# A change to a kernel

A Trainium2 kernel in Tile. Each change is traced through the code before it is run; then its result is given, and at the end why.

## The inputs

From the reference program:

~~~python
D_MODEL = 1024
BATCH = 1
SEQ = 2048
DEPTH = 2
D_MIX = D_MODEL
DN_HEADS = 4
DN_DK = 128
DN_DV = 128
DN_CONV = 4
DN_CHUNK = 64
DN_WIDTH = DN_HEADS * DN_DV
DN_KEY_WIDTH = DN_HEADS * DN_DK
GLA_HEADS = 4
GLA_DK = 64
GLA_DV = 128
GLA_GATE_RANK = 16
GLA_TAU = 16.0
GLA_CHUNK = 16
GLA_WIDTH = GLA_HEADS * GLA_DV
GLA_KEY_WIDTH = GLA_HEADS * GLA_DK
IN_SIZES = (DN_KEY_WIDTH, DN_KEY_WIDTH, DN_WIDTH,
            DN_WIDTH,
            DN_HEADS, DN_HEADS,
            GLA_KEY_WIDTH, GLA_KEY_WIDTH, GLA_WIDTH,
            GLA_WIDTH,
            GLA_GATE_RANK)
D_IN_PROJ = 3 * 512 + 512 + 4 + 4 + 256 + 256 + 512 + 512 + 16
DEEPNORM_ALPHA = (2.0 * DEPTH) ** 0.25
DEEPNORM_BETA = (8.0 * DEPTH) ** -0.25
NORM_EPS = 1e-6
kernel_name = "hymba_style_gdn_gla_deepnorm"
_drawn_inputs = setup_inputs
def setup_inputs(seed: int = 0) -> dict:
    key = jax.random.key(seed)
    ks = jax.random.split(key, 12)
    f32 = jnp.float32
    x = jax.random.normal(ks[0], (BATCH, SEQ, D_MODEL), f32)
    col_scale = jnp.concatenate([
        jnp.ones((2 * DN_KEY_WIDTH,), f32),
        jnp.full((DN_WIDTH,), DEEPNORM_BETA, f32),
        jnp.ones((DN_WIDTH + 2 * DN_HEADS + 2 * GLA_KEY_WIDTH,), f32),
        jnp.full((GLA_WIDTH,), DEEPNORM_BETA, f32),
        jnp.ones((GLA_WIDTH + GLA_GATE_RANK,), f32)])
    w_in = jax.random.normal(ks[1], (DEPTH, D_MODEL, D_IN_PROJ), f32) * (D_MODEL ** -0.5) * col_scale
    conv_w = jax.random.normal(ks[2], (DEPTH, DN_CONV, DN_KEY_WIDTH * 2 + DN_WIDTH), f32) * (DN_CONV ** -0.5)
    dn_a_log = jnp.log(jax.random.uniform(ks[3], (DEPTH, DN_HEADS), f32, 1.0, 16.0))
    dt = jnp.exp(jax.random.uniform(ks[4], (DEPTH, DN_HEADS), f32, math.log(1e-3), math.log(1e-1)))
    dn_dt_bias = dt + jnp.log(-jnp.expm1(-dt))
    gla_gate_w2 = jax.random.normal(ks[5], (DEPTH, GLA_GATE_RANK, GLA_KEY_WIDTH), f32) * (GLA_GATE_RANK ** -0.5)
    gla_gate_b = 0.1 * jax.random.normal(ks[6], (DEPTH, GLA_KEY_WIDTH), f32)
    dn_norm_g = 1.0 + 0.02 * jax.random.normal(ks[7], (DEPTH, DN_DV), f32)
    gla_norm_g = 1.0 + 0.02 * jax.random.normal(ks[8], (DEPTH, GLA_DV), f32)
    w_out = jax.random.normal(ks[9], (DEPTH, D_MIX, D_MODEL), f32) * (D_MIX ** -0.5) * DEEPNORM_BETA
    ln_g = 1.0 + 0.02 * jax.random.normal(ks[10], (DEPTH, D_MODEL), f32)
    ln_b = 0.02 * jax.random.normal(ks[11], (DEPTH, D_MODEL), f32)
    return {"x": x, "w_in": w_in, "conv_w": conv_w, "dn_a_log": dn_a_log,
            "dn_dt_bias": dn_dt_bias, "gla_gate_w2": gla_gate_w2, "gla_gate_b": gla_gate_b,
            "dn_norm_g": dn_norm_g, "gla_norm_g": gla_norm_g, "w_out": w_out,
            "ln_g": ln_g, "ln_b": ln_b}
def setup_inputs(seed=0):
    import zlib
    import numpy as np
    out = dict(_drawn_inputs(seed))
    spreads = {}
    factors = {'gla_gate_b': 5.837, 'dn_norm_g': 8.0, 'gla_norm_g': 8.0}
    for name, (base, spread) in spreads.items():
        noise = np.random.default_rng([zlib.crc32(name.encode()), seed]).standard_normal(out[name].shape)
        drawn = base * np.exp(spread * noise) if base else spread * noise
        out[name] = __import__('jax').numpy.asarray(drawn.astype(out[name].dtype))
    for name, factor in factors.items():
        out[name] = (out[name] * factor).astype(out[name].dtype)
    return out
~~~

## The kernel

This version passes the check below.

~~~python
import math
from contextlib import ExitStack
from functools import partial
import concourse.bass as bass
import concourse.tile as tile
from concourse import mybir
from concourse._compat import with_exitstack
F32 = mybir.dt.float32
F32R = mybir.dt.float32r
U8 = mybir.dt.uint8
AF = mybir.ActivationFunctionType
ALU = mybir.AluOpType
AX = mybir.AxisListType
PSUM = bass.MemoryType.PSUM
DRAM = bass.MemoryType.DRAM
P = 128
D = 1024
KT = D // P
BLK = 512
NC = BLK // P
HALF = 1024
NB = HALF // BLK
NCH = HALF // P
EPS = 1e-6
TAU = 16.0
Q0, K0, V0, Z0, B0, GQ0, GK0, GV0, GZ0, GR0 = 0, 512, 1024, 1536, 2048, 2056, 2312, 2568, 3080, 3592
SLOTS = {"xt": 4, "wh": 3, "wl": 3, "wr": 2, "oT": 10, "kT": 3, "kd": 3, "dec": 2, "U": 2, "Nn": 2, "lf": 2, "g4": 4,
         "qT": 2, "vb": 2, "raw": 2, "y": 3, "o": 2, "cc": 4, "ncc": 2, "sk": 2, "rk": 4, "sqq": 2, "ssd": 2, "rsd": 2,
         "ssq": 2, "rs": 2, "edec": 2, "bst": 2, "bmv": 2, "rst": 2, "nb": 2, "U32": 2}
BANKS = {"pj": 2, "tr": 3, "ch": 2, "mg": 1}
LEVELS_BLOCK = (64, 32, 16)
LEVELS_MASK = (8, 4, 2, 1)
@with_exitstack
def hymba_trunk(ctx: ExitStack, tc, x, w_in, conv_w, dn_a_log, dn_dt_bias, gla_gate_w2, gla_gate_b,
                dn_norm_g, gla_norm_g, w_out, ln_g, ln_b, out):
    nc = tc.nc
    depth = w_in.shape[0]
    seq = x.shape[1]
    n_half = seq // HALF
    alpha = (2.0 * 2) ** 0.25
    cp = ctx.enter_context(tc.tile_pool(name="cp", bufs=1))
    sb = ctx.enter_context(tc.tile_pool(name="sb", bufs=2))
    ps = ctx.enter_context(tc.tile_pool(name="ps", bufs=2, space=PSUM))
    dr = ctx.enter_context(tc.tile_pool(name="dr", bufs=2, space=DRAM))
    uid = [0]
    def T(shape, tag, dt=F32):
        uid[0] += 1
        return sb.tile(shape, dt, tag=tag, name=f"{tag}_{uid[0]}", bufs=SLOTS.get(tag, 1))
    def PS(shape, tag):
        uid[0] += 1
        return ps.tile(shape, F32, tag=tag, name=f"{tag}_{uid[0]}", bufs=BANKS[tag])
    def C(shape, name, dt=F32):
        return cp.tile(shape, dt, tag=name, name=name)
    def small(w, tag):
        return T([P, w], tag)
    ident = C([P, P], "ident")
    tri = C([P, P], "tri")
    strict = C([P, P], "strict")
    ones = C([P, P], "ones")
    nc.gpsimd.memset(ones, 1.0)
    nc.gpsimd.affine_select(out=ident, in_=ones, pattern=[[1, P]], base=0, channel_multiplier=-1,
                            compare_op=ALU.is_equal, fill=0.0)
    nc.gpsimd.affine_select(out=tri, in_=ones, pattern=[[1, P]], base=0, channel_multiplier=-1,
                            compare_op=ALU.is_ge, fill=0.0)
    nc.gpsimd.affine_select(out=strict, in_=ones, pattern=[[-1, P]], base=0, channel_multiplier=1,
                            compare_op=ALU.is_gt, fill=0.0)
    mhalf = C([P, 8], "mhalf")
    nc.gpsimd.memset(mhalf, -0.5)
    phalf = C([P, 8], "phalf")
    nc.gpsimd.memset(phalf, 0.5)
    m0 = C([P, P], "m0")
    nc.gpsimd.tensor_copy(m0, ident)
    nc.gpsimd.memset(m0[0:64, 64:128], 1.0)
    for r in (0, 64):
        nc.gpsimd.memset(m0[r:r + 32, r + 32:r + 64], 1.0)
    for r in (0, 32, 64, 96):
        nc.gpsimd.memset(m0[r:r + 16, r + 16:r + 32], 1.0)
    lmask = {}
    for s in LEVELS_MASK:
        n = 64 // s
        t1 = T([P, 64], "tmp")
        nc.gpsimd.affine_select(out=t1.rearrange("p (n s) -> p n s", s=s),
                                in_=ones[:, 0:64].rearrange("p (n s) -> p n s", s=s),
                                pattern=[[-2 * s, n], [0, s]], base=0, channel_multiplier=1,
                                compare_op=ALU.is_ge, fill=0.0)
        nc.gpsimd.affine_select(out=t1.rearrange("p (n s) -> p n s", s=s),
                                in_=t1.rearrange("p (n s) -> p n s", s=s),
                                pattern=[[2 * s, n], [0, s]], base=s - 1, channel_multiplier=-1,
                                compare_op=ALU.is_ge, fill=0.0)
        m = C([P, 64], f"lm{s}", U8)
        nc.gpsimd.tensor_copy(m, t1)
        lmask[s] = m
    oh8 = C([P, 8], "oh8")
    nc.gpsimd.affine_select(out=oh8, in_=ones[:, 0:8], pattern=[[-16, 8]], base=0, channel_multiplier=1,
                            compare_op=ALU.is_ge, fill=0.0)
    nc.gpsimd.affine_select(out=oh8, in_=oh8, pattern=[[16, 8]], base=15, channel_multiplier=-1,
                            compare_op=ALU.is_ge, fill=0.0)
    bd4 = C([P, 4], "bd4")
    nc.gpsimd.affine_select(out=bd4, in_=ones[:, 0:4], pattern=[[-32, 4]], base=0, channel_multiplier=1,
                            compare_op=ALU.is_ge, fill=0.0)
    nc.gpsimd.affine_select(out=bd4, in_=bd4, pattern=[[32, 4]], base=31, channel_multiplier=-1,
                            compare_op=ALU.is_ge, fill=0.0)
    tinit = C([P, 4, 32], "tinit")
    nc.gpsimd.memset(tinit, 0.0)
    for r in range(4):
        nc.vector.tensor_copy(tinit[:, r, :].rearrange("p (g r) -> p g r", r=4)[:, :, r], oh8)
    halo = C([P, 12, 3], "halo")
    qpad = [C([P, NC, 2, 64], f"qpad{i}") for i in range(2)]
    for t in qpad:
        nc.gpsimd.memset(t, 0.0)
    cw = C([P, 48], "cw")
    cwh = C([P, 48], "cwh")
    gd = C([P, 1], "gd")
    gg = C([P, 1], "gg")
    w2b = C([17, 256], "w2b")
    dtb = C([P, 4], "dtb")
    nega = C([P, 4], "nega")
    def bc(ap, n):
        return ap.unsqueeze(2).to_broadcast([ap.shape[0], ap.shape[1], n])
    def load_w(src, n_k, width_parts, k0=0):
        raw = T([P, n_k, sum(w for _, w in width_parts)], "wr")
        o = 0
        for c0, w in width_parts:
            nc.sync.dma_start(raw[:, :, o:o + w],
                              src[k0 * P:(k0 + n_k) * P, c0:c0 + w].rearrange("(k p) c -> p k c", p=P))
            o += w
        hi = T([P, n_k, o], "wh", F32R)
        nc.scalar.copy(hi, raw)
        lo = T([P, n_k, o], "wl", F32R)
        nc.vector.tensor_tensor(out=lo, in0=raw, in1=hi.bitcast(F32), op=ALU.subtract)
        return hi, lo
    def load_group(l, c0):
        return load_w(w_in[l], KT, [(c0, P)])
    later, anchor, tables = [], [], []
    def issue_after(ins, prev):
        tc.add_manual_dep(ins.ins, prev.ins.name,
                          mybir.DependencyInfo(mybir.DependencyClass.NoSync, mybir.DependencyReason.DATA),
                          reason="order")
    def run_later():
        while later:
            later.pop(0)()
    def proj_group(w, xtb):
        hi, lo = w
        xh, xl = xtb
        acc = PS([P, BLK], "pj")
        for k in range(KT):
            nc.tensor.matmul(acc, hi[:, k, :], xh[:, k, :], start=(k == 0), stop=False)
            nc.tensor.matmul(acc, hi[:, k, :], xl[:, k, :], start=False, stop=False)
        for k in range(KT):
            nc.tensor.matmul(acc, lo[:, k, :], xh[:, k, :], start=False, stop=(k == KT - 1))
        return acc
    def load_row(src, t):
        row = T([P, D], "g4")
        nc.sync.dma_start(row, src[t:t + P, :])
        return row
    def prep_xt(rows):
        hi = T([P, KT, BLK], "xt", F32R)
        lo = T([P, KT, BLK], "xt", F32R)
        for c in range(NC):
            row = rows[c]
            for kk in range(0, KT, 4):
                pt = PS([P, 4, P], "tr")
                for j in range(4):
                    nc.tensor.transpose(pt[:, j, :], row[:, (kk + j) * P:(kk + j + 1) * P], ident)
                h = hi[:, kk:kk + 4, c * P:(c + 1) * P]
                nc.scalar.copy(h, pt)
                nc.vector.tensor_tensor(out=lo[:, kk:kk + 4, c * P:(c + 1) * P], in0=pt,
                                        in1=h.bitcast(F32), op=ALU.subtract)
        return hi, lo
    def layer_params(l):
        nc.gpsimd.memset(halo, 0.0)
        cwr = T([48, P], "Tb")
        nc.sync.dma_start(cwr, conv_w[l].rearrange("k (g p) -> (k g) p", p=P))
        pt = PS([P, 48], "tr")
        nc.tensor.transpose(pt, cwr, ident[:48, :48])
        nc.vector.tensor_copy(cw, pt)
        nc.vector.tensor_scalar(out=cwh, in0=cw, scalar1=0.5, scalar2=None, op0=ALU.mult)
        nc.sync.dma_start(gd, dn_norm_g[l].rearrange("(p o) -> p o", o=1))
        nc.sync.dma_start(gg, gla_norm_g[l].rearrange("(p o) -> p o", o=1))
        nc.sync.dma_start(w2b[0:16, :], gla_gate_w2[l])
        nc.sync.dma_start(w2b[16:17, :], gla_gate_b[l].rearrange("(o e) -> o e", o=1))
        nc.sync.dma_start(dtb, dn_dt_bias[l].partition_broadcast(P))
        nc.sync.dma_start(nega, dn_a_log[l].partition_broadcast(P))
        nc.scalar.activation(nega, nega, AF.Exp)
        nc.vector.tensor_scalar(out=nega, in0=nega, scalar1=-1.0, scalar2=None, op0=ALU.mult)
    def load_v(l, p, with_small, between=lambda: None):
        parts = [(GV0 + 256 * p, 256)]
        if with_small:
            parts += [(B0, 8), (GR0, 16)]
        ws = []
        for k0, n in (((0, 3), (3, 3), (6, 2)) if with_small else ((0, 4), (4, 4))):
            h, lo = load_w(w_in[l], n, parts, k0)
            between()
            ws += [(h[:, i, :], lo[:, i, :]) for i in range(n)]
        return ws
    def proj_v(ws, xtb, b, sm):
        wd = ws[0][0].shape[-1]
        v = T([P, NC, 256], "g4")
        xh, xl = xtb
        for c in range(NC):
            acc = PS([P, BLK], "pj")[:, 0:wd]
            cs = slice(c * P, (c + 1) * P)
            for k in range(KT):
                nc.tensor.matmul(acc, xh[:, k, cs], ws[k][0], start=(k == 0), stop=False)
                nc.tensor.matmul(acc, xh[:, k, cs], ws[k][1], start=False, stop=False)
            for k in range(KT):
                nc.tensor.matmul(acc, xl[:, k, cs], ws[k][0], start=False, stop=(k == KT - 1))
            nc.scalar.copy(v[:, c, :], acc[:, 0:256])
            if wd > 256:
                nc.scalar.copy(sm[:, b * NC + c, :], acc[:, 256:280])
        return v
    def dn_gates(sm):
        W = NCH * 4
        v3 = lambda t: t.rearrange("p (c h) -> p c h", h=4)
        beta = small(W, "beta")
        tables.append(tc.keep_in_program_order(nc.scalar.preload_act_table_set("natural_log_exp_and_others")))
        issue_after(nc.scalar.activation(v3(beta), sm[:, :, 0:4], AF.Exp, scale=-1.0), tables[-1])
        nc.vector.tensor_scalar(out=beta, in0=beta, scalar1=1.0, scalar2=None, op0=ALU.add)
        nc.vector.reciprocal(beta, beta)
        g = small(W, "g")
        nc.vector.tensor_tensor(out=v3(g), in0=sm[:, :, 4:8],
                                in1=dtb.unsqueeze(1).to_broadcast([P, NCH, 4]), op=ALU.add)
        e = small(W, "ge")
        nc.scalar.activation(e, g, AF.Abs)
        nc.scalar.activation(e, e, AF.Exp, scale=-1.0)
        nc.scalar.activation(e, e, AF.Ln, bias=1.0)
        nc.vector.scalar_tensor_tensor(out=g, in0=g, scalar=0.0, in1=e, op0=ALU.max, op1=ALU.add)
        nc.vector.tensor_tensor(out=v3(g), in0=v3(g), in1=nega.unsqueeze(1).to_broadcast([P, NCH, 4]),
                                op=ALU.mult)
        pg = PS([P, 3, W], "ch")
        nc.tensor.matmul(pg[:, 0, :], tri, g, start=True, stop=True)
        nc.tensor.matmul(pg[:, 1, :], strict, g, start=True, stop=True)
        nc.tensor.matmul(pg[:, 2, :], ones, g, start=True, stop=True)
        eg = T([P, 4, W], "eg")
        nc.scalar.activation(eg[:, 0:3, :], pg, AF.Exp)
        nc.vector.tensor_scalar(out=eg[:, 3, :], in0=eg[:, 0, :], scalar1=-1.0, scalar2=None, op0=ALU.mult)
        gc = small(W, "gc")
        nc.vector.tensor_copy(gc, pg[:, 0, :])
        pr = PS([W, P], "ch")
        nc.tensor.matmul(pr, g, tri, start=True, stop=True)
        row = T([W, P], "Tb")
        nc.vector.tensor_copy(row, pr)
        grow = dr.tile([NCH, 4, P], F32, tag="gr", name=f"gr_{uid[0]}", bufs=2)
        nc.sync.dma_start(grow.rearrange("c h t -> (c h) t"), row)
        return (beta, eg), (gc, grow)
    def dn_decay(cums, n, decd):
        gc, grow = cums
        h, b = divmod(n, NB)
        d = T([P, NC, P], "dec")
        nc.sync.dma_start(d, grow[b * NC:(b + 1) * NC, h, :].unsqueeze(0).to_broadcast([P, NC, P]))
        for c in range(NC):
            i = (b * NC + c) * 4 + h
            r = nc.scalar.activation(d[:, c, :], d[:, c, :], AF.Relu, scale=-1.0, bias=gc[:, i:i + 1])
            if n == 0 and c == 0:
                issue_after(r, anchor[-1])
        nc.scalar.activation(d, d, AF.Exp, scale=-1.0)
        nc.gpsimd.affine_select(out=d, in_=d, pattern=[[0, NC], [1, P]], base=0, channel_multiplier=-1,
                                compare_op=ALU.is_ge, fill=0.0)
        nc.sync.dma_start(decd[n].rearrange("p (c t) -> p c t", c=NC), d)
    def gla_gates(sm, p, b):
        pt = PS([16, NC, P], "tr")
        for c in range(NC):
            nc.tensor.transpose(pt[:, c, :], sm[:, b * NC + c, 8:24], ident)
        grT = T([17, BLK], "y")
        nc.gpsimd.memset(grT, 1.0)
        nc.vector.tensor_copy(grT[0:16, :], pt.rearrange("p c t -> p (c t)"))
        pz = PS([P, BLK], "tr")
        nc.tensor.matmul(pz, w2b[:, p * P:(p + 1) * P], grT, start=True, stop=True)
        a = T([P, 515], "raw")[:, 0:BLK]
        nc.scalar.activation(a, pz, AF.Abs)
        issue_after(nc.scalar.activation(a, a, AF.Exp, scale=-1.0), tables[-1])
        nc.scalar.activation(a, a, AF.Ln, bias=1.0)
        nc.vector.scalar_tensor_tensor(out=a, in0=pz, scalar=0.0, in1=a, op0=ALU.min, op1=ALU.subtract)
        B = T([P, BLK], "lf")
        for c in range(NC):
            cs = slice(c * P, (c + 1) * P)
            nc.vector.tensor_tensor_scan(out=B[:, cs], data0=ones, data1=a[:, cs], initial=0.0,
                                         op0=ALU.mult, op1=ALU.add)
        return B
    def finish_head(o, gain):
        pt = PS([P, NC, P], "ch")
        for c in range(NC):
            tc.keep_in_program_order(nc.tensor.transpose(pt[:, c, :], o[:, c, :], ident))
        oT = T([P, BLK], "oT")
        nc.scalar.activation(oT, pt.rearrange("p c t -> p (c t)"), AF.Copy, scale=gain)
        return oT
    def gla_qk(pq, pk):
        qT = T([P, BLK], "qT")
        kT = T([P, BLK], "kT")
        nc.scalar.activation(qT, pq, AF.Copy, scale=0.125)
        nc.scalar.copy(kT, pk)
        return qT, kT
    def gla_block(p, qk, B, v, S):
        it = 1.0 / TAU
        qT, kT = qk
        B3 = B.rearrange("p (c t) -> p c t", c=NC)
        QE = T([P, BLK], "vb")
        EB = T([P, BLK], "y")
        anchor.append(nc.scalar.activation(EB, B, AF.Exp, scale=it))
        nc.vector.tensor_tensor(out=QE, in0=qT, in1=EB, op=ALU.mult)
        edec = small(NC, "edec")
        nc.vector.tensor_copy(edec, EB.rearrange("p (c t) -> p c t", c=NC)[:, :, P - 1])
        A = T([P, NC, 2, P], "g4")
        d0 = [PS([P, NC, P], "tr") for _ in range(2)]
        for h in range(2):
            r = slice(64 * h, 64 * h + 64)
            for c in range(NC):
                cs = slice(c * P, (c + 1) * P)
                nc.tensor.matmul(d0[h][:, c, :], kT[r, cs], qT[r, cs], start=True, stop=True)
        def level(s):
            n = BLK // (2 * s)
            w = T([P, 515], "raw")[:, 0:BLK]
            w3 = w.rearrange("p (n t) -> p n t", n=n)
            Bn = B.rearrange("p (n t) -> p n t", n=n)
            nc.vector.tensor_tensor(out=w3, in0=Bn, in1=Bn[:, :, s - 1:s].to_broadcast([P, n, 2 * s]),
                                    op=ALU.subtract)
            nc.scalar.activation(w3[:, :, 0:s], w3[:, :, 0:s], AF.Exp, scale=-it)
            nc.scalar.activation(w3[:, :, s:], w3[:, :, s:], AF.Exp, scale=it)
            lv = T([P, BLK], "y")
            l3 = lv.rearrange("p (n t) -> p n t", n=n)
            nc.vector.tensor_tensor(out=l3[:, :, 0:s], in0=w3[:, :, 0:s],
                                    in1=kT.rearrange("p (n t) -> p n t", n=n)[:, :, 0:s], op=ALU.mult)
            nc.vector.tensor_tensor(out=l3[:, :, s:], in0=w3[:, :, s:],
                                    in1=qT.rearrange("p (n t) -> p n t", n=n)[:, :, s:], op=ALU.mult)
            return lv
        for s in LEVELS_BLOCK:
            lv = level(s)
            for h in range(2):
                r = slice(64 * h, 64 * h + 64)
                for c in range(NC):
                    for j in range(0, P, 2 * s):
                        nc.tensor.matmul(d0[h][j:j + s, c, j + s:j + 2 * s],
                                         lv[r, c * P + j:c * P + j + s],
                                         lv[r, c * P + j + s:c * P + j + 2 * s], start=True, stop=True)
        run_later()
        for h in range(2):
            nc.vector.tensor_tensor(out=A[:, :, h, :], in0=d0[h], in1=m0.unsqueeze(1).to_broadcast([P, NC, P]),
                                    op=ALU.mult)
        for s in LEVELS_MASK:
            n = BLK // (2 * s)
            q3 = qT.rearrange("p (n t) -> p n t", n=n)[:, :, s:]
            Bn = B.rearrange("p (n t) -> p n t", n=n)
            w = T([P, 515], "raw")[:, 0:BLK]
            if s > 1:
                w3 = w.rearrange("p (n t) -> p n t", n=n)
                nc.vector.tensor_tensor(out=w3, in0=Bn, in1=Bn[:, :, s - 1:s].to_broadcast([P, n, 2 * s]),
                                        op=ALU.subtract)
                nc.scalar.activation(w3[:, :, 0:s], w3[:, :, 0:s], AF.Exp, scale=-it)
                nc.scalar.activation(w3[:, :, s:], w3[:, :, s:], AF.Exp, scale=it)
                e3 = w3[:, :, s:]
                nc.vector.tensor_tensor(out=w3[:, :, 0:s], in0=w3[:, :, 0:s],
                                        in1=kT.rearrange("p (n t) -> p n t", n=n)[:, :, 0:s], op=ALU.mult)
                left = w
            else:
                e3 = w[:, 0:n].unsqueeze(2)
                nc.vector.tensor_tensor(out=e3, in0=Bn[:, :, 1:2], in1=Bn[:, :, 0:1], op=ALU.subtract)
                nc.scalar.activation(e3, e3, AF.Exp, scale=it)
                left = kT
            qp = qpad[s in (8, 2)]
            for h in range(2):
                r = slice(64 * h, 64 * h + 64)
                dst = qp[r, :, h, :].rearrange("p c (n s) -> p c n s", s=s)
                c4 = lambda t: t[r].rearrange("p (c n) s -> p c n s", c=NC)
                nc.vector.tensor_tensor(out=dst, in0=c4(e3), in1=c4(q3), op=ALU.mult)
            pl = PS([P, NC, P], "tr")
            for c in range(NC):
                nc.tensor.matmul(pl[:, c, :], left[:, c * P:(c + 1) * P], qp[:, c].rearrange("p h i -> p (h i)"),
                                 start=True, stop=True)
            dst = A.rearrange("p c h (n t) -> p (c h) n t", t=2 * s)[:, :, :, s:]
            msk = lmask[s].rearrange("p (n s) -> p n s", s=s).unsqueeze(1).to_broadcast([P, 2 * NC, 64 // s, s])
            nc.vector.copy_predicated(dst, msk, pl.rearrange("p c (h n s) -> p (c h) n s", h=2, s=s))
        KE = T([P, 515], "raw")[:, 0:BLK]
        nc.vector.tensor_tensor(out=KE.rearrange("p (c t) -> p c t", c=NC),
                                in0=B3[:, :, P - 1:P].to_broadcast([P, NC, P]), in1=B3, op=ALU.subtract)
        nc.scalar.activation(KE, KE, AF.Exp, scale=it)
        nc.vector.tensor_tensor(out=KE, in0=KE, in1=kT, op=ALU.mult)
        pt = PS([P, NC, P], "tr")
        for c in range(NC):
            nc.tensor.transpose(pt[:, c, :], KE[:, c * P:(c + 1) * P], ident)
        kend = T([P, NC, P], "kd")
        nc.scalar.copy(kend, pt)
        os_ = [T([P, NC, P], "o") for _ in range(2)]
        ssq = small(2 * NC, "ssq")
        for c in range(NC):
            cs = slice(c * P, (c + 1) * P)
            pn = PS([P, P], "mg")
            for h in range(2):
                r = slice(64 * h, 64 * h + 64)
                po = PS([P, P], "ch")
                nc.tensor.matmul(po, A[:, c, h, :], v[:, c, h * P:(h + 1) * P], start=True, stop=False)
                nc.tensor.matmul(po, QE[r, cs], S[r, :], start=False, stop=True)
                nc.scalar.activation(T([P, P], "sq", mybir.dt.bfloat16), po, AF.Square, scale=P ** -0.5, accum_out=ssq[:, 2 * c + h:2 * c + h + 1])
                nc.vector.tensor_copy(os_[h][:, c, :], po)
                nc.tensor.matmul(pn[r, :], kend[:, c, r], v[:, c, h * P:(h + 1) * P], start=True, stop=True)
            nc.vector.scalar_tensor_tensor(out=S, in0=S, scalar=edec[:, c:c + 1], in1=pn, op0=ALU.mult, op1=ALU.add)
            s2 = ssq[:, 2 * c:2 * c + 2]
            nc.vector.tensor_scalar(out=s2, in0=s2, scalar1=EPS, scalar2=None, op0=ALU.add)
            nc.gpsimd.tensor_tensor(out=s2, in0=s2, in1=mhalf[:, 0:2], op=ALU.pow)
            for h in range(2):
                nc.scalar.activation(os_[h][:, c, :], os_[h][:, c, :], AF.Copy, scale=ssq[:, 2 * c + h:2 * c + h + 1])
        return [(os_[h], gg) for h in range(2)]
    def conv_silu(acc, grp, dst_tag, by_tanh=False):
        raw = T([P, 515], "raw")
        nc.gpsimd.tensor_copy(raw[:, 0:3], halo[:, grp, :])
        nc.scalar.copy(raw[:, 3:515], acc)
        nc.gpsimd.tensor_copy(halo[:, grp, :], raw[:, 512:515])
        w = cwh if by_tanh else cw
        y = T([P, BLK], "y")
        nc.scalar.activation(y, acc, AF.Copy, scale=w[:, 36 + grp:37 + grp])
        for k in (2, 1, 0):
            nc.vector.scalar_tensor_tensor(out=y, in0=raw[:, k:k + BLK], scalar=w[:, 12 * k + grp:12 * k + grp + 1],
                                           in1=y, op0=ALU.mult, op1=ALU.add)
        dst = T([P, BLK], dst_tag)
        if by_tanh:
            nc.scalar.activation(dst, y, AF.Tanh)
            nc.vector.scalar_tensor_tensor(out=dst, in0=dst, scalar=1.0, in1=y, op0=ALU.add, op1=ALU.mult)
        else:
            nc.scalar.activation(dst, y, AF.Silu)
        return dst
    def transpose4(src):
        pt = PS([P, NC, P], "tr")
        for c in range(NC):
            nc.tensor.transpose(pt[:, c, :], src[:, c * P:(c + 1) * P], ident)
        return pt
    def sumsq4(pt, dst):
        for c in range(NC):
            nc.scalar.activation(T([P, P], "sq", mybir.dt.bfloat16), pt[:, c, :], AF.Square, accum_out=dst[:, c:c + 1])
    def diag4(Nb):
        return bass.AP(Nb.tensor, Nb.offset, [Nb.ap[0], (4 * 32 + 4, 8), (32, 4), (1, 4)])
    def dn_cols(gates, h, b):
        beta, eg = gates
        hs = lambda t: t.rearrange("p (c h) -> p c h", h=4)[:, b * NC:(b + 1) * NC, h]
        return hs(beta), eg.rearrange("p f (c h) -> p f c h", h=4)[:, :, b * NC:(b + 1) * NC, h]
    def dn_keys(l, h, b, wk, xtb, gates, decd):
        beta, eg = dn_cols(gates, h, b)
        dec = T([P, NC, P], "dec")
        nc.sync.dma_start(dec, decd[h * NB + b].rearrange("p (c t) -> p c t", c=NC))
        kT = conv_silu(proj_group(wk, xtb), 4 + h, "kT", h == 0 and b == 0)
        pt = transpose4(kT)
        sk = small(NC, "sk")
        sumsq4(pt, sk)
        nc.vector.tensor_scalar(out=sk, in0=sk, scalar1=EPS, scalar2=None, op0=ALU.add)
        kd = T([P, NC, P], "kd")
        nc.vector.tensor_tensor(out=kd, in0=pt, in1=bc(eg[:, 1], P), op=ALU.mult)
        cc = small(NC, "cc")
        nc.vector.reciprocal(cc, sk)
        nc.vector.tensor_tensor(out=cc, in0=cc, in1=beta, op=ALU.mult)
        ncc = small(NC, "ncc")
        nc.vector.tensor_scalar(out=ncc, in0=cc, scalar1=-1.0, scalar2=None, op0=ALU.mult)
        rk = small(NC, "rk")
        nc.gpsimd.tensor_tensor(out=rk, in0=sk, in1=phalf[:, 0:NC], op=ALU.pow)
        pk = PS([P, NC, P], "tr")
        for c in range(NC):
            ks = kT[:, c * P:(c + 1) * P]
            nc.tensor.matmul(pk[:, c, :], ks, ks, start=True, stop=True)
        Nn = T([P, NC, P], "Nn")
        for c in range(NC):
            nc.vector.scalar_tensor_tensor(out=Nn[:, c, :], in0=pk[:, c, :], scalar=ncc[:, c:c + 1], in1=dec[:, c, :],
                                           op0=ALU.mult, op1=ALU.mult)
        Nd = T([P, NC, 32], "Nd")
        for r in range(4):
            rs_ = slice(32 * r, 32 * r + 32)
            if r % 2:
                nc.vector.tensor_copy(Nd[rs_], Nn[rs_, :, rs_])
            else:
                nc.scalar.copy(Nd[rs_], Nn[rs_, :, rs_])
        nd = dr.tile([NC, P, 32], F32, tag="nd", name=f"nd_{l}_{h}_{b}_{uid[0]}", bufs=3)
        nc.sync.dma_start(nd.rearrange("c p i -> p c i"), Nd)
        Nb = T([P, 32, 32], "g4")
        nc.sync.dma_start(Nb, nd.rearrange("c (r j) i -> (c r) (j i)", r=4).unsqueeze(0).to_broadcast([8, 16, 1024]))
        V = T([P, 8, 4, 4], "V")
        nc.vector.tensor_copy(V, diag4(Nb))
        nc.gpsimd.memset(V.rearrange("p n j i -> p n (j i)")[:, :, 0:16:5], 1.0)
        t8 = T([P, 8, 2], "t8")
        def axpy(dst, a, m, w):
            nc.vector.tensor_tensor(out=t8[:, :, 0:w], in0=a, in1=m, op=ALU.mult)
            nc.vector.tensor_tensor(out=dst, in0=dst, in1=t8[:, :, 0:w], op=ALU.add)
        axpy(V[:, :, 0, 2:3], V[:, :, 0, 1:2], V[:, :, 1, 2:3], 1)
        axpy(V[:, :, 0, 3:4], V[:, :, 0, 1:2], V[:, :, 1, 3:4], 1)
        axpy(V[:, :, 0:2, 3], V[:, :, 0:2, 2], V[:, :, 2, 3:4].to_broadcast([P, 8, 2]), 2)
        Tb = T([P, 4, 32], "Tb")
        NbT = Nb.rearrange("p j i -> p i j")
        for n in range(8):
            w, t4 = 4 * n, tinit[:, :, 4 * n:4 * n + 4]
            if n:
                tmp = T([P, 16 * 32], "tmp")[:, 0:16 * w].rearrange("p (c i j) -> p c i j", c=4, i=4)
                nc.vector.tensor_tensor(out=tmp, in0=Tb[:, :, 0:w].unsqueeze(2).to_broadcast([P, 4, 4, w]),
                                        in1=NbT[:, w:w + 4, 0:w].unsqueeze(1).to_broadcast([P, 4, 4, w]), op=ALU.mult)
                R = T([P, 4, 4], "R")
                nc.vector.tensor_reduce(R, tmp, axis=AX.X, op=ALU.add)
                nc.vector.tensor_tensor(out=R, in0=R, in1=t4, op=ALU.add)
            else:
                R = t4
            t2 = T([P, 16 * 32], "tmp")[:, 0:64].rearrange("p (c i j) -> p c i j", c=4, i=4)
            nc.vector.tensor_tensor(out=t2, in0=R.unsqueeze(2).to_broadcast([P, 4, 4, 4]),
                                    in1=V[:, n].rearrange("p j i -> p i j").unsqueeze(1).to_broadcast([P, 4, 4, 4]),
                                    op=ALU.mult)
            nc.vector.tensor_reduce(Tb[:, :, w:w + 4], t2, axis=AX.X, op=ALU.add)
        ud = dr.tile([NC, 4, 8, 4, 32], F32, tag="ud", name=f"ud_{l}_{h}_{b}_{uid[0]}", bufs=3)
        nc.sync.dma_start(ud.rearrange("c r g s i -> g (c r) (s i)"), Tb)
        U32 = T([P, NC, 32], "U32")
        nc.sync.dma_start(U32, ud.rearrange("c r g s i -> (r g s) c i"))
        return kT, kd, dec, cc, rk, Nn, U32
    def dn_merge(keys):
        kT, kd, dec, cc, rk, Nn, U32 = keys
        U = T([P, NC, P], "U")
        nc.vector.tensor_tensor(out=U.rearrange("p c (r i) -> p c r i", r=4),
                                in0=U32.unsqueeze(2).to_broadcast([P, NC, 4, 32]),
                                in1=bd4.unsqueeze(1).unsqueeze(3).to_broadcast([P, NC, 4, 32]), op=ALU.mult)
        T32 = T([P, NC, 32], "Nd")
        T64 = T([64, NC, 64], "T64")
        nc.gpsimd.memset(T64[0:32, :, 32:64], 0.0)
        nc.vector.transpose(T32.rearrange("p c i -> p (c i)"), U32.rearrange("p c i -> p (c i)"))
        nc.vector.tensor_copy(T64[0:32, :, 0:32], T32[0:32])
        nc.scalar.copy(T64[32:64, :, 32:64], T32[32:64])
        py = PS([P, NC, 32], "mg")
        for c in range(NC):
            for a in (0, 64):
                nc.tensor.matmul(py[a + 32:a + 64, c, :], Nn[a:a + 32, c, a + 32:a + 64], T32[a:a + 32, c, :],
                                 start=True, stop=True)
        Y = T([P, NC, 64], "Y")[:, :, 0:32]
        nc.scalar.copy(Y[32:64], py[32:64])
        nc.vector.tensor_copy(Y[96:128], py[96:128])
        pz = PS([P, NC, 32], "mg")
        for c in range(NC):
            for a in (0, 64):
                nc.tensor.matmul(pz[a:a + 32, c, :], Y[a + 32:a + 64, c, :], U32[a + 32:a + 64, c, :],
                                 start=True, stop=True)
            nc.tensor.matmul(pz[32:64, c, :], U32[32:64, c, :], Y[32:64, c, :], start=True, stop=True)
        nc.vector.tensor_copy(U[0:32, :, 32:64], pz[0:32])
        nc.scalar.copy(T64[32:64, :, 0:32], pz[32:64])
        nc.vector.tensor_copy(U[64:96, :, 96:128], pz[64:96])
        py = PS([P, NC, 64], "mg")
        for c in range(NC):
            nc.tensor.matmul(py[64:128, c, :], Nn[0:64, c, 64:128], T64[:, c, :], start=True, stop=True)
        Y2 = T([P, NC, 64], "Y")
        nc.scalar.copy(Y2[64:128], py[64:128])
        pz = PS([64, NC, 64], "mg")
        for c in range(NC):
            nc.tensor.matmul(pz[:, c, :], Y2[64:128, c, :], U[64:128, c, 64:128], start=True, stop=True)
        nc.scalar.copy(U[0:64, :, 64:128], pz)
        return U
    def dn_rest(h, b, wv, wq, xtb, gates, keys, S):
        kT, kd, dec, cc, rk = keys[0:5]
        _, eg = dn_cols(gates, h, b)
        pt = transpose4(conv_silu(proj_group(wv, xtb), 8 + h, "y"))
        vb = T([P, NC, P], "vb")
        nc.vector.tensor_tensor(out=vb, in0=pt, in1=bc(rk, P), op=ALU.mult)
        qT = conv_silu(proj_group(wq, xtb), h, "qT")
        pa = PS([P, NC, P], "tr")
        for c in range(NC):
            cs = slice(c * P, (c + 1) * P)
            nc.tensor.matmul(pa[:, c, :], kT[:, cs], qT[:, cs], start=True, stop=True)
        at = T([P, NC, P], "at")
        nc.vector.tensor_tensor(out=at, in0=pa, in1=dec, op=ALU.mult)
        sq_ = small(NC, "sqq")
        sumsq4(transpose4(qT), sq_)
        nc.vector.tensor_scalar(out=sq_, in0=sq_, scalar1=128.0 * EPS, scalar2=128.0 * EPS * EPS,
                                op0=ALU.mult, op1=ALU.add)
        U = dn_merge(keys)
        o = T([P, NC, P], "o")
        ssq = small(NC, "ssd")
        def scale_o(c):
            tc.keep_in_program_order(
                nc.scalar.activation(o[:, c, :], o[:, c, :], AF.Copy, scale=ssq[:, c:c + 1]))
        for c in range(NC):
            cs = slice(c * P, (c + 1) * P)
            p1 = PS([P, 2, P], "ch")
            nc.tensor.matmul(p1[:, 0, :], kT[:, cs], S, start=True, stop=True)
            nc.tensor.matmul(p1[:, 1, :], qT[:, cs], S, start=True, stop=True)
            rr = T([P, P], "rr")
            nc.vector.scalar_tensor_tensor(out=rr, in0=p1[:, 0, :], scalar=eg[:, 3, c:c + 1], in1=vb[:, c, :],
                                           op0=ALU.mult, op1=ALU.add)
            qs = T([P, P], "qs")
            nc.scalar.activation(qs, p1[:, 1, :], AF.Copy, scale=eg[:, 0, c:c + 1])
            p2 = PS([P, P], "ch")
            nc.tensor.matmul(p2, U[:, c, :], rr, start=True, stop=True)
            vn = T([P, P], "vn")
            nc.vector.tensor_scalar(out=vn, in0=p2, scalar1=cc[:, c:c + 1], scalar2=None, op0=ALU.mult)
            if c:
                scale_o(c - 1)
            p3 = PS([P, 2, P], "ch")
            nc.tensor.matmul(p3[:, 0, :], kd[:, c, :], vn, start=True, stop=True)
            nc.tensor.matmul(p3[:, 1, :], at[:, c, :], vn, start=True, stop=True)
            if c == 0:
                run_later()
            nc.vector.scalar_tensor_tensor(out=S, in0=S, scalar=eg[:, 2, c:c + 1], in1=p3[:, 0, :],
                                           op0=ALU.mult, op1=ALU.add)
            nc.vector.tensor_tensor(out=o[:, c, :], in0=qs, in1=p3[:, 1, :], op=ALU.add)
            nc.scalar.activation(T([P, P], "sq", mybir.dt.bfloat16), o[:, c, :], AF.Square, scale=P ** -0.5,
                                 accum_out=ssq[:, c:c + 1])
            s1 = ssq[:, c:c + 1]
            nc.vector.tensor_tensor(out=s1, in0=s1, in1=sq_[:, c:c + 1], op=ALU.add)
            nc.gpsimd.tensor_tensor(out=s1, in0=s1, in1=mhalf[:, 0:1], op=ALU.pow)
        scale_o(NC - 1)
        return o, gd
    def gate(w, xtb, get, by_tanh=False):
        acc = proj_group(w, xtb)
        oT = get()
        y = T([P, BLK], "y")
        if by_tanh:
            nc.scalar.activation(y, acc, AF.Tanh, scale=0.5)
            nc.vector.scalar_tensor_tensor(out=y, in0=y, scalar=1.0, in1=acc, op0=ALU.add, op1=ALU.mult)
            nc.vector.scalar_tensor_tensor(out=oT, in0=oT, scalar=0.5, in1=y, op0=ALU.mult, op1=ALU.mult)
        else:
            nc.scalar.activation(y, acc, AF.Silu)
            nc.vector.tensor_tensor(out=oT, in0=oT, in1=y, op=ALU.mult)
    def load_wo(l, n):
        hi = T([P, KT, BLK], "xt", F32R)
        lo = T([P, KT, BLK], "xt", F32R)
        for k in range(0, KT, 2):
            ks = slice(k, k + 2)
            raw = T([P, 2, BLK], "g4")
            nc.sync.dma_start(raw, w_out[l][k * P:(k + 2) * P, n * BLK:(n + 1) * BLK]
                              .rearrange("(k p) c -> p k c", p=P))
            nc.scalar.copy(hi[:, ks, :], raw)
            nc.vector.tensor_tensor(out=lo[:, ks, :], in0=raw, in1=hi[:, ks, :].bitcast(F32), op=ALU.subtract)
        return hi, lo
    def split_o(c, oTs, og):
        b, cs = c // NC, slice((c % NC) * P, (c % NC + 1) * P)
        oh = T([P, KT, P], "wh", F32R)
        ol = T([P, KT, P], "wl", F32R)
        gl = T([P, 4, P], "o")
        nc.sync.dma_start(gl, og[b][:, :, cs].rearrange("h p t -> p h t"))
        parts = [(slice(e, e + 1), oTs[e][b][:, cs].unsqueeze(1)) for e in range(4)] + [(slice(4, 8), gl)]
        for ks, src in parts:
            nc.scalar.copy(oh[:, ks, :], src)
            nc.vector.tensor_tensor(out=ol[:, ks, :], in0=src, in1=oh[:, ks, :].bitcast(F32), op=ALU.subtract)
        return oh, ol
    def out_half(o2, wo, n, y, st):
        (oh, ol), (wh, wl) = o2, wo
        acc = PS([P, BLK], "pj")
        for k in range(KT):
            nc.tensor.matmul(acc, oh[:, k, :], wh[:, k, :], start=(k == 0), stop=False)
            nc.tensor.matmul(acc, oh[:, k, :], wl[:, k, :], start=False, stop=False)
        for k in range(KT):
            nc.tensor.matmul(acc, ol[:, k, :], wh[:, k, :], start=False, stop=(k == KT - 1))
        nc.vector.scalar_tensor_tensor(out=y, in0=y, scalar=alpha, in1=acc, op0=ALU.mult, op1=ALU.add)
        nc.vector.bn_stats(st[:, n, :], y)
    def norm_rows(ys, st, lng, lnb, dst):
        mv = T([P, 2], "bmv")
        nc.vector.bn_aggr(mv, st)
        rst = small(1, "rst")
        nc.vector.tensor_scalar(out=rst, in0=mv[:, 1:2], scalar1=EPS, scalar2=None, op0=ALU.add)
        nc.gpsimd.tensor_tensor(out=rst, in0=rst, in1=mhalf[:, 0:1], op=ALU.pow)
        for n, y in enumerate(ys):
            nc.vector.scalar_tensor_tensor(out=y, in0=y, scalar=mv[:, 0:1], in1=lng[n], op0=ALU.subtract, op1=ALU.mult)
        for n, y in enumerate(ys):
            cs = slice(n * BLK, (n + 1) * BLK)
            nc.vector.scalar_tensor_tensor(out=y, in0=y, scalar=rst, in1=lnb[n], op0=ALU.mult, op1=ALU.add)
            nc.sync.dma_start(dst[:, cs], y)
    def out_proj(l, so, do, src, dst, oTs, og, wo, last):
        lng, lnb = [], []
        for dst_, src_, tag in ((lng, ln_g[l], "dec"), (lnb, ln_b[l], "Nn")):
            for n in range(2):
                t = T([P, BLK], tag)
                nc.sync.dma_start(t, src_[n * BLK:(n + 1) * BLK].partition_broadcast(P))
                dst_.append(t)
        for c0 in range(0, NCH, 2):
            cks = (c0, c0 + 1)
            o2, ys, sts = {}, {}, {}
            order = [(c, n) for c in cks for n in range(2)] if c0 < NCH - 2 or last else [(c, n) for n in range(2) for c in cks]
            for c, n in order:
                if n == 0:
                    ys[c] = [T([P, BLK], t) for t in ("kT", "kd")]
                    for i in range(2):
                        nc.sync.dma_start(ys[c][i], src[so + c * P:so + (c + 1) * P, i * BLK:(i + 1) * BLK])
                    o2[c] = split_o(c, oTs, og)
                    sts[c] = T([P, 2, 6], "bst")
                out_half(o2[c], wo[n], n, ys[c][n], sts[c])
                if n == 1:
                    norm_rows(ys[c], sts[c], lng, lnb, dst[do + c * P:do + (c + 1) * P, :])
    cur = x[0]
    for l in range(depth):
        if l == depth - 1:
            nxt = out[0]
        else:
            nxt = [dr.tile([HALF, D], F32, tag=f"xs{i}", name=f"xs_{l}_{i}", bufs=1) for i in range(n_half)]
        Sg, Sd = [], []
        for p in range(2):
            s = T([P, P], f"Sg{p}")
            nc.gpsimd.memset(s, 0.0)
            Sg.append(s)
        for h in range(4):
            s = T([P, P], f"Sd{h}")
            nc.gpsimd.memset(s, 0.0)
            Sd.append(s)
        for hf in range(n_half):
            t0 = hf * HALF
            src, so = (cur, t0) if not isinstance(cur, list) else (cur[hf], 0)
            dst, do = (nxt, t0) if not isinstance(nxt, list) else (nxt[hf], 0)
            sm = T([P, NCH, 24], "sm")
            og = [dr.tile([4, P, BLK], F32, tag=f"og{b}", name=f"og_{l}_{hf}_{b}", bufs=2) for b in range(NB)]
            oTs = [[None] * NB for _ in range(4)]
            keys, wk = {}, {}
            def keys_of(n):
                h, b = divmod(n, NB)
                if h < 4:
                    if b == 0:
                        wk[h] = load_group(l, K0 + P * h)
                    keys[n] = dn_keys(l, h, b, wk[h], xt[b], gates, decd)
            xt, vt, lfs, qk, wqk, og_t = [], {}, {}, {}, {}, {}
            def gla_load(p, b):
                lfs[p, b] = gla_gates(sm, p, b)
                if b == 0:
                    wqk[p] = load_group(l, GQ0 + P * p), load_group(l, GK0 + P * p)
                qk[p, b] = gla_qk(*(proj_group(w, xt[b]) for w in wqk[p]))
            def gla(p, b):
                outs = gla_block(p, qk[p, b], lfs[p, b], vt[p, b], Sg[p])
                og_t[p, b] = [None, None]
                def finish(h):
                    og_t[p, b][h] = finish_head(*outs[h])
                later.extend([lambda: finish(0), lambda: finish(1)])
            rows = [load_row(src, so)]
            wv0 = load_v(l, 0, True)
            rows += [load_row(src, so + c * P) for c in range(1, NC)]
            for b in range(NB):
                if b:
                    rows = [load_row(src, so + b * BLK + c * P) for c in range(NC)]
                xt.append(prep_xt(rows))
                if b == 0 and hf == 0:
                    layer_params(l)
                vt[0, b] = proj_v(wv0, xt[b], b, sm)
            decd = dr.tile([4 * NB, P, BLK], F32, tag="decd", name=f"decd_{l}_{hf}", bufs=2)
            gates, cums = dn_gates(sm)
            gla_load(0, 0)
            gla(0, 0)
            gla_load(0, 1)
            wv1 = load_v(l, 1, False)
            vt[1, 0] = proj_v(wv1, xt[0], 0, sm)
            for n in range(4):
                dn_decay(cums, n, decd)
            gla(0, 1)
            vt[1, 1] = proj_v(wv1, xt[1], 1, sm)
            gla_load(1, 0)
            gla(1, 0)
            gla_load(1, 1)
            for n in range(4, 4 * NB):
                dn_decay(cums, n, decd)
            keys_of(0)
            def gla_gate(e):
                w = load_group(l, GZ0 + P * e)
                for b in range(NB):
                    get = lambda: og_t[e // 2, b][e % 2]
                    gate(w, xt[b], get, e == 0)
                    nc.sync.dma_start(og[b][e], get())
            def dn_gate(hs, bs=range(NB)):
                for b in bs:
                    for h in hs:
                        if (h, "z") not in wk:
                            wk[h, "z"] = load_group(l, Z0 + P * h)
                        gate(wk[h, "z"], xt[b], lambda: oTs[h][b])
            gla_gate(0)
            gla(1, 1)
            gates_at = {0: (gla_gate, 1), 1: (gla_gate, 2), 2: (gla_gate, 3), 3: (dn_gate, [0]), 5: (dn_gate, [1])}
            def dn_finish(h, b, t):
                oTs[h][b] = finish_head(*t)
            for h in range(4):
                for b in range(NB):
                    n = h * NB + b
                    keys_of(n + 1)
                    if b == 0:
                        wv = load_group(l, V0 + P * h)
                        wq = load_group(l, Q0 + P * h)
                    later.append(partial(dn_finish, h, b, dn_rest(h, b, wv, wq, xt[b], gates, keys.pop(n), Sd[h])))
                    if n in gates_at:
                        f, a = gates_at[n]
                        f(a)
            dn_gate([2, 3], [0])
            dn_gate([2], [1])
            run_later()
            dn_gate([3], [1])
            wo = [load_wo(l, n) for n in range(2)]
            out_proj(l, so, do, src, dst, oTs, og, wo, l == depth - 1 and hf == n_half - 1)
        cur = nxt
_INS = ["x", "w_in", "conv_w", "dn_a_log", "dn_dt_bias", "gla_gate_w2", "gla_gate_b", "dn_norm_g", "gla_norm_g",
        "w_out", "ln_g", "ln_b"]
def kernel(**inputs):
    import numpy as _np
    import concourse.bacc as _bacc
    import concourse.tile as _tile
    from concourse import mybir as _mybir
    from concourse.bass_utils import run_bass_kernel_spmd as _run
    nc = _bacc.Bacc("TRN2", target_bir_lowering=False, num_devices=1)
    arrays, args = {}, []
    for name in _INS:
        a = _np.ascontiguousarray(inputs[name])
        arrays[f"in_{name}_dram"] = a
        args.append(nc.dram_tensor(f"in_{name}_dram", a.shape, _mybir.dt.from_np(a.dtype), kind="ExternalInput").ap())
    args.append(nc.dram_tensor("out_0_dram", inputs["x"].shape, F32, kind="ExternalOutput").ap())
    with _tile.TileContext(nc) as tc:
        hymba_trunk(tc, *args)
    r = _run(nc, [arrays], core_ids=[0])
    return r.results[0]["out_0_dram"]
~~~

## The check

Each version is built for the chip and then run in the instruction-level simulator with its race detector on. The run must end, and the outputs must be finite and agree with the reference within bounds. A version can fail by a data race, a semaphore race, a deadlock, NaN or inf, wrong values, a read of memory that it has not written, or a refusal by the build. The simulator fills memory that was never written with NaN and refuses most reads of bytes that still belong to an earlier tile. Tile gives a tile its slot at its first write; tiles of one tag take their slots in the order in which the code first writes them, while other ready work may be reordered; a deadlock over slots is found when the kernel is built.

## Change 1, to the kernel above

~~~diff
--- before.py
+++ after.py
@@ -68,13 +68,10 @@
     nc.gpsimd.memset(mhalf, -0.5)
     phalf = C([P, 8], "phalf")
     nc.gpsimd.memset(phalf, 0.5)
-    m0 = C([P, P], "m0")
-    nc.gpsimd.tensor_copy(m0, ident)
-    nc.gpsimd.memset(m0[0:64, 64:128], 1.0)
-    for r in (0, 64):
-        nc.gpsimd.memset(m0[r:r + 32, r + 32:r + 64], 1.0)
-    for r in (0, 32, 64, 96):
-        nc.gpsimd.memset(m0[r:r + 16, r + 16:r + 32], 1.0)
+    m0 = C([P, 32], "m0")
+    for r in range(0, P, 32):
+        nc.gpsimd.tensor_copy(m0[r:r + 32], ident[r:r + 32, r:r + 32])
+        nc.gpsimd.memset(m0[r:r + 16, 16:32], 1.0)
     lmask = {}
     for s in LEVELS_MASK:
         n = 64 // s
@@ -87,8 +84,9 @@
                                 in_=t1.rearrange("p (n s) -> p n s", s=s),
                                 pattern=[[2 * s, n], [0, s]], base=s - 1, channel_multiplier=-1,
                                 compare_op=ALU.is_ge, fill=0.0)
-        m = C([P, 64], f"lm{s}", U8)
-        nc.gpsimd.tensor_copy(m, t1)
+        m = C([P, 16], f"lm{s}", U8)
+        for r in range(0, P, 32):
+            nc.gpsimd.tensor_copy(m[r:r + 32], t1[r:r + 32, r // 2:r // 2 + 16])
         lmask[s] = m
     oh8 = C([P, 8], "oh8")
     nc.gpsimd.affine_select(out=oh8, in_=ones[:, 0:8], pattern=[[-16, 8]], base=0, channel_multiplier=1,
@@ -301,12 +299,14 @@
         edec = small(NC, "edec")
         nc.vector.tensor_copy(edec, EB.rearrange("p (c t) -> p c t", c=NC)[:, :, P - 1])
         A = T([P, NC, 2, P], "g4")
-        d0 = [PS([P, NC, P], "tr") for _ in range(2)]
-        for h in range(2):
-            r = slice(64 * h, 64 * h + 64)
-            for c in range(NC):
-                cs = slice(c * P, (c + 1) * P)
-                nc.tensor.matmul(d0[h][:, c, :], kT[r, cs], qT[r, cs], start=True, stop=True)
+        nc.gpsimd.memset(A, 0.0)
+        d64 = PS([64, NC, 2, 64], "tr")
+        d32 = PS([P, 2, NC, 2, 32], "tr")
+        for c in range(NC):
+            for h in range(2):
+                for j in range(0, P, 32):
+                    r, cs = slice(64 * h, 64 * h + 64), slice(c * P + j, c * P + j + 32)
+                    nc.tensor.matmul(d32[j:j + 32, 0, c, h, :], kT[r, cs], qT[r, cs], start=True, stop=True)
         def level(s):
             n = BLK // (2 * s)
             w = T([P, 515], "raw")[:, 0:BLK]
@@ -325,17 +325,23 @@
             return lv
         for s in LEVELS_BLOCK:
             lv = level(s)
-            for h in range(2):
-                r = slice(64 * h, 64 * h + 64)
-                for c in range(NC):
+            for c in range(NC):
+                for h in range(2):
+                    r = slice(64 * h, 64 * h + 64)
                     for j in range(0, P, 2 * s):
-                        nc.tensor.matmul(d0[h][j:j + s, c, j + s:j + 2 * s],
-                                         lv[r, c * P + j:c * P + j + s],
-                                         lv[r, c * P + j + s:c * P + j + 2 * s], start=True, stop=True)
+                        dst = (d64[:, c, h, :] if s == 64 else d32[j:j + s, 1, c, h, :] if s == 32
+                               else d32[j:j + s, 0, c, h, s:])
+                        nc.tensor.matmul(dst, lv[r, c * P + j:c * P + j + s], lv[r, c * P + j + s:c * P + j + 2 * s],
+                                         start=True, stop=True)
+            if s == 64:
+                nc.scalar.copy(A[0:64, :, :, 64:128], d64)
+            elif s == 32:
+                for j in (0, 64):
+                    nc.scalar.copy(A[j:j + 32, :, :, j + 32:j + 64], d32[j:j + 32, 1])
         run_later()
-        for h in range(2):
-            nc.vector.tensor_tensor(out=A[:, :, h, :], in0=d0[h], in1=m0.unsqueeze(1).to_broadcast([P, NC, P]),
-                                    op=ALU.mult)
+        Ad = T([P, NC, 2, 32], "Y")
+        nc.vector.tensor_tensor(out=Ad.rearrange("p c h i -> p (c h) i"), in0=d32[:, 0].rearrange("p c h i -> p (c h) i"),
+                                in1=m0.unsqueeze(1).to_broadcast([P, 2 * NC, 32]), op=ALU.mult)
         for s in LEVELS_MASK:
             n = BLK // (2 * s)
             q3 = qT.rearrange("p (n t) -> p n t", n=n)[:, :, s:]
@@ -362,13 +368,17 @@
                 dst = qp[r, :, h, :].rearrange("p c (n s) -> p c n s", s=s)
                 c4 = lambda t: t[r].rearrange("p (c n) s -> p c n s", c=NC)
                 nc.vector.tensor_tensor(out=dst, in0=c4(e3), in1=c4(q3), op=ALU.mult)
-            pl = PS([P, NC, P], "tr")
+            pl = PS([P, NC, 2, 16], "tr")
             for c in range(NC):
-                nc.tensor.matmul(pl[:, c, :], left[:, c * P:(c + 1) * P], qp[:, c].rearrange("p h i -> p (h i)"),
-                                 start=True, stop=True)
-            dst = A.rearrange("p c h (n t) -> p (c h) n t", t=2 * s)[:, :, :, s:]
-            msk = lmask[s].rearrange("p (n s) -> p n s", s=s).unsqueeze(1).to_broadcast([P, 2 * NC, 64 // s, s])
-            nc.vector.copy_predicated(dst, msk, pl.rearrange("p c (h n s) -> p (c h) n s", h=2, s=s))
+                for j in range(0, P, 32):
+                    nc.tensor.matmul(pl[j:j + 32, c, :, :], left[:, c * P + j:c * P + j + 32],
+                                     qp[:, c, :, j // 2:j // 2 + 16], start=True, stop=True)
+            dst = Ad.rearrange("p c h (n t) -> p (c h) n t", t=2 * s)[:, :, :, s:]
+            msk = lmask[s].rearrange("p (n s) -> p n s", s=s).unsqueeze(1).to_broadcast([P, 2 * NC, 16 // s, s])
+            nc.vector.copy_predicated(dst, msk, pl.rearrange("p c h (n s) -> p (c h) n s", s=s))
+        for j in range(0, P, 32):
+            copy = nc.vector.tensor_copy if j % 64 else nc.scalar.copy
+            copy(A[j:j + 32, :, :, j:j + 32], Ad[j:j + 32])
         KE = T([P, 515], "raw")[:, 0:BLK]
         nc.vector.tensor_tensor(out=KE.rearrange("p (c t) -> p c t", c=NC),
                                 in0=B3[:, :, P - 1:P].to_broadcast([P, NC, P]), in1=B3, op=ALU.subtract)
~~~

### Trace

1. Hunks in order.
- `m0` shrinks to `[P, 32]`, built per quadrant on GpSimd from `ident` plus a memset of `[r:r+16, 16:32]`.
- `lmask[s]` shrinks to `[P, 16]` U8, copied from `t1[r:r+32, r//2:r//2+16]`.
- `A` (tag g4) gets a GpSimd zero memset. `d0` is replaced by PSUM `d64` `[64,4,2,64]` and `d32` `[P,2,4,2,32]`, tag tr, 3 banks. The diagonal k·q matmuls loop c, h, j.
- Level matmuls now loop c outer, h inner, into `d64` or `d32`. ScalarE copies go to `A` after s=64 and s=32.
- New `Ad` `[P,4,2,32]` in tag Y (1 slot), equal to `d32[:,0]` times `m0`.
- `pl` becomes `[P,4,2,16]`, written per quadrant. `copy_predicated` targets `Ad`. Four diagonal copies move `Ad` into `A`.

2. Is `m0` right? Partition r+i holds 1 at column i, and rows r..r+15 hold 1 in columns 16..31. That is the diagonal plus the s=16 block, local to each 32×32 block. Starts 0, 32, 64, 96 are quadrant starts. All 32 columns are written by the copy.

3. Is `lmask` the matching window? `t1[p, n*s+i]` is 1 where 2sn ≤ p ≤ 2sn+s−1. For p in r..r+31, n runs from r/(2s) to (r+31)/(2s), so the columns run r/2..r/2+15. With s=8 and r=32, n=2,3 gives columns 16..31, which equals `r // 2:r // 2 + 16`. In `qp`, column n*s+i is token 2sn+s+i, so tokens j..j+31 are columns j/2..j/2+15, as `qp[:, c, :, j // 2:j // 2 + 16]` slices. The `dst` view of `Ad` is `[P, 8, 16/s, s]`, and `msk` and `pl` have the same shape. The indices agree.

4. PSUM sizes and tr slots. `d64` is 4·2·64·4 = 2048 B and `d32` is 2·4·2·32·4 = 2048 B, one bank each. `d32` is written first, then `d64`. `d64` is free after its copy and `d32` after the `Ad` multiply. `run_later()` between them uses tag ch. `pl` takes the third slot and cycles. No wait on a tr slot depends on a later instruction.

5. Are unwritten PSUM bytes read? `d32[:,0]` is written for all j, c, h over 32 columns. `d32[:,1]` is written only on partitions 0..31 and 64..95 (j = 0, 64 for s=32), and `d32[j:j + 32, 1]` for j in (0, 64) reads just those. `d64` is fully written over c, h. `pl` is fully written over c and four j. Every matmul has `start=True`, which clears bits and not data, so neighbouring results in the bank survive. The s=16 level overwrites `[j:j+16, 0, c, h, 16:32]`, the region `m0` keeps.

6. Is `A` covered? The memset zeroes everything. s=64 fills `[0:64, 64:128]`, s=32 fills `[0:32,32:64]` and `[64:96,96:128]`, and the last copies fill the four diagonal blocks. The lower part stays 0, as the old `m0` multiply made it. The memset is the new first write of `A` and comes earlier than the old one. g4 has 4 slots. At `gla(0,0)` the live tiles are `vt[0,0]`, `vt[0,1]`, `A`. At `gla(0,1)` they are `vt[0,1]`, `vt[1,0]`, `A`. At `gla(1,0)` they are `vt[1,0]`, `vt[1,1]`, `A`. At `gla(1,1)` they are `vt[1,1]`, `A`, and `Nb` of `keys_of(0)`, whose readers precede in code. No g4 write sits between the new and old first-write points, so the slot count holds.

7. Tag Y with one slot. `Ad` is 4·2·32·4 = 1024 B, the same as `T([P, NC, 64], "Y")`, so SBUF does not grow. `Ad` dies at the diagonal copies inside `gla_block`. `dn_merge`'s `Y` and `Y2` come later in code and die within `dn_merge`, before the next half's `gla`. The chain has no cycle.

8. ScalarE reading `d32[j:j+32, 1]` while TensorE writes s=16 blocks into `d32[:,0]`. This is the same bank and quadrants 0 and 2. The Trainium skill, "PSUM — Partial Sum Buffer", states that two engines in one bank × quadrant collide even at disjoint columns. These are two different engines on one tile, and Tile serialises such a same-bank pair. The copy and the s=16 matmuls are ordered, as is the VectorE read afterwards.

9. TensorE against TensorE in `d32`. The operands are `kT[r, cs]`, `qT[r, cs]` with `r = slice(64 * h, 64 * h + 64)`. The Trainium skill, "TensorE: Matmul & The Clock Gate", states that the row tile comes from the operands' start partition and that matmuls on different row groups run concurrently. So h=0 is row tile 0 and h=1 is row tile 64. By hand for c=0:
- h=0 issues j = 0, 32, 64, 96 into quadrants 0..3, fp32 columns 0..31.
- h=1 follows at once into the same quadrants, columns 32..63.
- c=1 returns to row tile 0 at columns 64..95, and c=3, h=1 ends at 224..255.

All of these land in the single bank of `d32`. The write of h=1, j=0 and the write of h=0, j=0 share bank and quadrant 0 and come from different row tiles.

10. Does anything order them? Tile gives two TensorE instructions queue order only, which does not suffice across row tiles. The columns are disjoint, and no data dependency between the two yields a semaphore. No other engine touches `d32` between these matmuls. The PSUM page named in step 8 warns that different row tiles cannot access one bank at the same time, that software must synchronise them, and that error 1004 was measured from 4 columns per matmul. These write 32. The removed `d0 = [PS([P, NC, P], "tr") for _ in range(2)]` gave each h its own bank, which was the separation. Nothing in the new lines replaces it.

11. The same in `d64`. For s=64, `j` is 0 only. c=0, h=0 writes `d64[:,0,0,:]` from row tile 0. The very next matmul writes `d64[:,0,1,:]` from row tile 64. Both cover partitions 0..63 of one bank with 64 columns, directly adjacent in the queue. The s=32 and s=16 levels repeat the alternation in `d32`.

12. Remaining places. The `pl` matmuls read `left[:, ...]` over all 128 partitions, so they use one row tile and four column tiles on separate quadrants, which may share a bank. Their moving operand `[128, 2, 16]` steps 64 elements inside the partition. `copy_predicated` has one PSUM input, with `Ad` and the mask both starting at partition 0. The GpSimd operands are all SBUF. The diagonal copies keep input and output on the same start partition.

13. Weighing. Values, coverage, slots and space close in steps 2 to 8. The fault of steps 9 to 11 is in program structure on every schedule: unsynchronised TensorE writes from row tiles 0 and 64 into one PSUM bank. It is met at the first `gla(0, 0)`, in the diagonal matmuls into `d32`. The forecast is a PSUM bank conflict reported as a data race. A refusal at build for the same pair is the lesser alternative.

Verdict before the run: it fails with a data race (chance of passing: 13 in 100).

### Result

The version failed with a data race.

~~~text
PsumBankConflict: PSUM bank conflict (core 0): PE WRITE(tr_89_673) and the earlier PE WRITE(tr_89_673) both use PSUM bank 0, partitions 0-31, and nothing orders them: the earlier instruction is PE instruction #319 and engine PE is only synchronized with PE instructions through #314. PSUM collision: two Tensor Engine matmuls from different row tiles (stationary operands at SBUF partitions 0 and 64, tiling mode 64x32) write the same PSUM bank quadrant (partitions 0-31 and 0-31) without ordering. The PE array runs different row tiles of one tiling mode concurrently; on trn2 this is NRT error 1004 (PSUM_COLLISION) at 4 or more fp32 columns per matmul and silently wrong sums at 1-2 columns.
Prior Instruction I-674 :  PE Matmult wait:S[Activation_49]>=55 out=[dt.float32@tr_89_673_set:[[512, 32], [1, 32]]] in=[dt.float32@qT_82_660_set:[[512, 64], [1, 32]], dt.float32@kT_83_661_set:[[512, 64], [1, 32]]] start_tensor_calc=True stop_tensor_calc=True tile_size=(64, 32) tile_position=(0, 0) 
Current Instruction I-678 :  PE Matmult out=[dt.float32@tr_89_673_set+32:[[512, 32], [1, 32]]] in=[dt.float32@qT_82_660_set+32768:[[512, 64], [1, 32]], dt.float32@kT_83_661_set+32768:[[512, 64], [1, 32]]] start_tensor_calc=True stop_tensor_calc=True tile_size=(64, 32) tile_position=(64, 0) 
~~~

## Trying a fix

Steps 9 to 11 found this fault. In the message, I-674 and I-678 both write `tr_89_673`, the `d32` tile, in bank 0, partitions 0-31: h=0 at `tile_position=(0, 0)`, h=1 at `(64, 0)` and `+32`. `d64` mixes both heads too. Each head needs its own bank, as `d0` gave it.

~~~diff
--- before.py
+++ after.py
@@ -301,11 +301,12 @@
         A = T([P, NC, 2, P], "g4")
         nc.gpsimd.memset(A, 0.0)
-        d64 = PS([64, NC, 2, 64], "tr")
-        d32 = PS([P, 2, NC, 2, 32], "tr")
+        dd = [PS([P, BLK], "tr") for _ in range(2)]
+        d32 = [t[:, 0:256].rearrange("p (f c i) -> p f c i", f=2, c=NC) for t in dd]
+        d64 = [t[0:64, 256:512].rearrange("p (c i) -> p c i", c=NC) for t in dd]
         for c in range(NC):
             for h in range(2):
                 for j in range(0, P, 32):
                     r, cs = slice(64 * h, 64 * h + 64), slice(c * P + j, c * P + j + 32)
-                    nc.tensor.matmul(d32[j:j + 32, 0, c, h, :], kT[r, cs], qT[r, cs], start=True, stop=True)
+                    nc.tensor.matmul(d32[h][j:j + 32, 0, c, :], kT[r, cs], qT[r, cs], start=True, stop=True)
         def level(s):
             n = BLK // (2 * s)
@@ -330,17 +331,20 @@
                     r = slice(64 * h, 64 * h + 64)
                     for j in range(0, P, 2 * s):
-                        dst = (d64[:, c, h, :] if s == 64 else d32[j:j + s, 1, c, h, :] if s == 32
-                               else d32[j:j + s, 0, c, h, s:])
+                        dst = (d64[h][:, c, :] if s == 64 else d32[h][j:j + s, 1, c, :] if s == 32
+                               else d32[h][j:j + s, 0, c, s:])
                         nc.tensor.matmul(dst, lv[r, c * P + j:c * P + j + s], lv[r, c * P + j + s:c * P + j + 2 * s],
                                          start=True, stop=True)
             if s == 64:
-                nc.scalar.copy(A[0:64, :, :, 64:128], d64)
+                for h in range(2):
+                    nc.scalar.copy(A[0:64, :, h, 64:128], d64[h])
             elif s == 32:
                 for j in (0, 64):
-                    nc.scalar.copy(A[j:j + 32, :, :, j + 32:j + 64], d32[j:j + 32, 1])
+                    for h in range(2):
+                        nc.scalar.copy(A[j:j + 32, :, h, j + 32:j + 64], d32[h][j:j + 32, 1])
         run_later()
         Ad = T([P, NC, 2, 32], "Y")
-        nc.vector.tensor_tensor(out=Ad.rearrange("p c h i -> p (c h) i"), in0=d32[:, 0].rearrange("p c h i -> p (c h) i"),
-                                in1=m0.unsqueeze(1).to_broadcast([P, 2 * NC, 32]), op=ALU.mult)
+        for h in range(2):
+            nc.vector.tensor_tensor(out=Ad[:, :, h, :], in0=d32[h][:, 0],
+                                    in1=m0.unsqueeze(1).to_broadcast([P, NC, 32]), op=ALU.mult)
         for s in LEVELS_MASK:
             n = BLK // (2 * s)
~~~

Each bank now receives matmuls from one row tile, at every level. Per head, 256 columns hold both `d32` planes and 256 hold `d64`: 2048 B, exactly one bank, so two `tr` slots stay held and the third serves `pl`. Every region read is written, and Tile orders the copies against later matmuls. The remaining risks are a hidden refusal of the narrow `pl` matmuls at partition 96 and a slot cycle from the earlier first write of `A`; both look small. Chance of passing: 87 in 100.

The patched version passed the check.

The run confirms that the per-head tiles in `dd` cure the collision, with the narrow masks, `Ad` and `pl` kept; the patched version was not run on a chip. The patch gives up an overlap: each `d64[h]` now shares a bank with `d32[h]`, so Tile orders the s=64 copy against the s=32 matmuls, and that bank stays held until the `Ad` multiply. The code shows no other place to mend.

## Why change 1 failed

The Trainium skill, "PSUM — Partial Sum Buffer", gives the rule: different row tiles may not use one bank at the same time, and software must synchronise them. Queue order on TensorE does not. Before the change, one `d0` tile per h kept the two row tiles in separate banks. A chip would be harmed too (not run): that page measured error 1004 from 4 fp32 columns per matmul, and these write 32.

The trace in hindsight. Steps 9 and 10 decided it, and both hold: step 9 picked the pair of matmuls, and step 10 the lost protection.

The message comes from the simulator, which closes step 13's alternative of a refusal at build. The conflicts that step 11 adds, in `d64` and in the later levels, were not reached by the failing run. The patched version does not have them, since `d64[h]` and `d32[h]` lie in per-head tiles. It keeps the new masks, the `A` memset, `Ad` in tag Y and `pl`, which supports steps 2, 3, 6, 7 and 12 in the simulator.

To carry over. When a change regroups matmul outputs into fewer PSUM tiles, list for each bank the start partitions of the operands of the matmuls that write it. Two different starts in one tiling mode, such as 0 and 64 with 64-row operands, writing one bank quadrant with no wait or explicit drain between them collide even at disjoint columns.
